# A change to a kernel

A Trainium2 kernel in raw Bass. Each change is traced through the code before it is run; then its result is given, and at the end why.

## The inputs

From the reference program:

~~~python
D_MODEL = 1024
BATCH = 1
SEQ = 256
DEPTH = 2
DEC_BATCH = 8
DEC_SEQ = 8
PAST_LEN = 2048
PAGE_SIZE = 128
N_EVEN = (DEPTH + 1) // 2
N_ODD = DEPTH // 2
NORM_EPS = 1e-6
MLA_HEADS = 8
MLA_NOPE = 64
MLA_ROPE = 32
MLA_V = 64
MLA_Q_RANK = 384
MLA_KV_RANK = 256
MLA_LAT = MLA_KV_RANK + MLA_ROPE
MLA_SCALE = (MLA_NOPE + MLA_ROPE) ** -0.5
ROPE_THETA = 10000.0
Q_BLOCK = 128
RWKV_HEADS = 8
RWKV_HEAD = 64
RWKV_DIM = RWKV_HEADS * RWKV_HEAD
RWKV_W_LORA = 64
RWKV_A_LORA = 64
RWKV_G_LORA = 128
RWKV_PROJ = 3 * RWKV_DIM + RWKV_W_LORA + RWKV_A_LORA + RWKV_G_LORA
RWKV_SPLITS = [RWKV_DIM, 2 * RWKV_DIM, 3 * RWKV_DIM, 3 * RWKV_DIM + RWKV_W_LORA, 3 * RWKV_DIM + RWKV_W_LORA + RWKV_A_LORA]
RWKV_LN_EPS = 64e-5
EVEN_IN = MLA_Q_RANK + MLA_LAT + RWKV_PROJ
EVEN_MIX = MLA_HEADS * MLA_V + RWKV_DIM
GLA_HEADS = 4
GLA_DK = 128
GLA_DV = 256
GLA_KDIM = GLA_HEADS * GLA_DK
GLA_VDIM = GLA_HEADS * GLA_DV
GLA_GATE_RANK = 16
GLA_GATE_NORM = 16.0
GLA_CHUNK = 64
D_FF = 2816
~~~

The reference program's inputs, by name, type and shape:

~~~text
x_prompt: float32 [1, 256, 1024]
x_sample: float32 [8, 8, 1024]
cache_mla: float32 [1, 160, 128, 288]
state_rwkv: float32 [1, 8, 8, 64, 64]
state_rwkv_shift: float32 [1, 8, 1792]
state_gla: float32 [1, 8, 4, 128, 256]
page_table: int32 [8, 16]
norm_mix_even: float32 [1, 1024]
norm_ffn_even: float32 [1, 1024]
w_in_even: float32 [1, 1024, 2464]
mla_q_norm: float32 [1, 384]
mla_kv_norm: float32 [1, 256]
mla_w_uq: float32 [1, 384, 768]
mla_w_uk: float32 [1, 256, 8, 64]
mla_w_uv: float32 [1, 256, 8, 64]
rwkv_mu: float32 [1, 1792]
rwkv_w0: float32 [1, 512]
rwkv_w2: float32 [1, 64, 512]
rwkv_a0: float32 [1, 512]
rwkv_a2: float32 [1, 64, 512]
rwkv_g2: float32 [1, 128, 512]
rwkv_k_k: float32 [1, 8, 64]
rwkv_k_a: float32 [1, 8, 64]
rwkv_r_k: float32 [1, 8, 64]
rwkv_ln_g: float32 [1, 8, 64]
rwkv_ln_b: float32 [1, 8, 64]
w_out_even: float32 [1, 1024, 1024]
ffn_w_gu_even: float32 [1, 1024, 5632]
ffn_w_down_even: float32 [1, 2816, 1024]
norm_mix_odd: float32 [1, 1024]
norm_ffn_odd: float32 [1, 1024]
w_in_odd: float32 [1, 1024, 3088]
gla_a2: float32 [1, 16, 512]
gla_ab: float32 [1, 512]
gla_norm: float32 [1, 4, 256]
w_out_odd: float32 [1, 1024, 1024]
moe_router: float32 [1, 1024, 8]
moe_w_gu: float32 [1, 8, 1024, 7168]
moe_w_down: float32 [1, 8, 3584, 1024]
final_norm: float32 [1024]
~~~

## The kernel

This version passes the check below. Parts that the changes do not touch are left out, as marked.

~~~python
from contextlib import ExitStack
import numpy as np
import concourse.bass as bass
from concourse import mybir
F32 = mybir.dt.float32
F32R = mybir.dt.float32r
I32 = mybir.dt.int32
ALU = mybir.AluOpType
ACT = mybir.ActivationFunctionType
AX_X = mybir.AxisListType.X
P = 128
D = 1024
DC = D // P
SEQ, NB, DS = 256, 8, 8
TOK = SEQ + NB * DS
TILES = [(0, P), (P, P), (2 * P, NB * DS)]
PAST, PAGE = 2048, 128
NPAGE = PAST // PAGE
H = 8
NOPE, ROPE, VD = 64, 32, 64
# ... lines 21 to 23 left out
RH, RD = 8, 64
# ... lines 25 to 32 left out
DFF, DFE = 2816, 3584
# ... lines 34 to 49 left out
def constants():
# ... lines 51 to 104 left out
    cols, at, parts = {}, 0, []
    for k, a in f.items():
        a = np.ascontiguousarray(a, dtype=np.float32)
        cols[k] = (at, a.shape[1])
        at += a.shape[1]
        parts.append(a)
    return cols, np.concatenate(parts, 1)
class Signal:
    def __init__(self, sem):
        self.sem, self.n = sem, 0
# ... lines 115 to 119 left out
def model(nc, A, O):
# ... lines 121 to 123 left out
    def sem(name):
        names[0] += 1
        layer_sems.append(nc.alloc_semaphore(f"{name}_{names[0]}"))
        return layer_sems[-1]
# ... lines 128 to 139 left out
    with ctx:
        CC, _ = constants()
        consts = sbuf(ctx, "consts", [P, sum(n for _, n in CC.values())])
        def C(name, rows=P, lo=0, hi=None):
            at, n = CC[name]
            return consts[0:rows, at + lo:at + (n if hi is None else hi)]
# ... lines 146 to 181 left out
        at, r_ = 0, []
        for n in (3 * NE + 3, 192, 192, 3 * NE, 3 * NE, 3 * 8, NE, 24, 24, 24, 24, 8, 4):
            r_.append(hrow[:, at:at + n])
# ... lines 185 to 195 left out
        ps = [ctx.enter_context(nc.psum_tensor(f"bank{b}", [P, 512], F32)) for b in range(8)]
# ... lines 197 to 210 left out
        class Linear:
            def __init__(self, name, tiles, banks):
                self.full, self.act, self.dve = sem(name + "_full"), sem(name + "_act"), sem(name + "_dve")
                self.tiles, self.banks = tiles, banks
                assert len(banks) % 2 == 0
            def pe(self, pe, weights, chunks, rhs, ready=None, rows=None):
                nb = len(self.banks)
                for t in range(self.tiles):
# ... lines 219 to 227 left out
            def out(self, t, rows=P):
                return ps[self.banks[t % len(self.banks)]][0:rows, 0:TOK]
            def run_act(self, s, body):
                for t in range(0, self.tiles, 2):
                    s.wait_ge(self.full, t + 1)
                    body(t).then_inc(self.act, 1)
            def run_dve(self, v, body):
                for t in range(1, self.tiles, 2):
# ... lines 236 to 249 left out
                dv(v, last)
            def pe(t):
                t.wait_ge(sq_ready, 1)
                for k in range(chunks):
                    mm = t.matmul(ps[bank][:, 0:TOK], C("ones"), scratch[:, k, :], start=(k == 0), stop=(k == chunks - 1))
                mm.then_inc(sum_ready, 1)
            def act(s):
                s.wait_ge(var_ready, 1)
                s.activation(rstd[:, :], rstd[:, :], ACT.Sqrt).then_inc(rstd_ready, 1)
            return dve, pe, act
        def product(t, out, w_hi, w_lo, x_hi, x_lo, start, stop):
# ... lines 261 to 266 stand in the diff
                ring = sbuf(st, name + "_ring", [P, NS, DC * 256])
                whi = sbuf(st, name + "_w_hi", [P, NSP, DC * 256], F32R)
                wlo = sbuf(st, name + "_w_lo", [P, NSP, DC * 256], F32R)
                xhi = sbuf(st, name + "_x_hi", [P, DC, TOK], F32R)
                xlo = sbuf(st, name + "_x_lo", [P, DC, TOK], F32R)
                landed = [sem(f"{name}_landed{i}") for i in range(NS)]
                x_split, hi_ready, split, full = (sem(f"{name}_{x}") for x in ("x_split", "hi_ready", "piece_split", "full"))
                taken = {"act": sem(name + "_act"), "dve": sem(name + "_dve")}
                before = [sum(o[4] == outs[n][4] for o in outs[:n]) for n in range(len(outs))]
                def view(buf, slot, i):
                    n = pieces[i][1]
                    return buf[:, slot, 0:DC * n].rearrange("p (c n) -> p c n", c=DC)
# ... lines 279 to 286 left out
                with nc.Block() as block:
# ... lines 288 to 295 left out
                    def _(s):
                        if norm:
                            norm[2](s)
                        for i in range(len(pieces)):
                            if i >= NSP:
                                s.wait_ge(full, sum(o[0] <= i - NSP for o in outs))
                            s.wait_ge(landed[i % NS], 16 * (i // NS + 1))
                            s.activation(view(whi, i % NSP, i), view(ring, i % NS, i), ACT.Copy).then_inc(hi_ready, 1)
# ... lines 304 to 306 left out
                    def _(v):
                        if norm:
                            norm[0](v)
                        for i in range(len(pieces)):
                            if i < 2:
                                part = slice(DC // 2 * i, DC // 2 * (i + 1))
                                dv(v, v.tensor_copy(xhi[:, part, :], src[:, part, :]))
                                v.tensor_tensor(xlo[:, part, :], src[:, part, :], xhi[:, part, :].bitcast(F32), ALU.subtract).then_inc(x_split, 1)
                            v.wait_ge(hi_ready, i + 1)
                            v.tensor_tensor(view(wlo, i % NSP, i), view(ring, i % NS, i), view(whi, i % NSP, i).bitcast(F32), ALU.subtract).then_inc(split, 1)
# ... lines 317 to 319 left out
                    def _(t):
                        if norm:
                            norm[1](t)
                        for n, (piece, at, width, tile, _, _) in enumerate(outs):
# ... lines 324 to 327 left out
                            for k in range(DC):
                                if n == 0 and k % (DC // 2) == 0:
                                    t.wait_ge(x_split, k // (DC // 2) + 1)
                                w_hi, w_lo = (view(b, piece % NSP, piece)[:, k, at:at + width] for b in (whi, wlo))
                                if tile is None:
                                    mm = product(t, shape(n), w_hi, w_lo, xhi[:, k, :], xlo[:, k, :], k == 0, k == DC - 1)
                                else:
                                    toks = slice(TILES[tile][0], TILES[tile][0] + TILES[tile][1])
                                    mm = product(t, shape(n), xhi[:, k, toks], xlo[:, k, toks], w_hi, w_lo, k == 0, k == DC - 1)
# ... lines 337 to 339 left out
        with ExitStack() as ev:
# ... lines 341 to 346 left out
            with ExitStack() as ml:
# ... lines 348 to 357 left out
                with ExitStack() as st:
                    NS, NSP, NBK = 4, 3, 6
# ... lines 360 to 363 left out
                    whi = sbuf(st, "proj_w_hi", [P, NSP, DC * 256], F32R)
                    wlo = sbuf(st, "proj_w_lo", [P, NSP, DC * 256], F32R)
                    xhi = sbuf(st, "proj_x_hi", [P, DC, TOK], F32R)
                    xlo = sbuf(st, "proj_x_lo", [P, DC, TOK], F32R)
# ... lines 368 to 373 left out
                    (turned, x_act, x_dve, vec_full, vec_ready, x_hi, x_split, sq_ready, sum_full, rt_ready, hi_ready, split, full, taken,
                     sq2_ready, sum2_full, rt2_ready) = (sem(f"proj_{x}") for x in (
                         "x_turned", "x_act", "x_dve", "vec_full", "vec_ready", "x_hi", "x_split", "sq_ready", "sum_full", "root_ready", "hi_ready",
# ... lines 377 to 382 left out
                    def piece_view(buf, slot, i):
                        n = pieces[i][1]
                        return buf[:, slot, 0:DC * n].rearrange("p (c n) -> p c n", c=DC)
                    with nc.Block() as block:
# ... lines 387 to 414 left out
                        def _(t):
                            t.wait_ge(ident_in, 16)
                            for g in range(6):
                                i, half = g // 2, g % 2
                                if half == 0:
# ... lines 420 to 423 left out
                                for c in range(4):
                                    mm = t.transpose(ps[g % 4][:, c * P:c * P + r], xtok[i][0:r, (4 * half + c) * P:(4 * half + c + 1) * P],
# ... lines 426 to 429 left out
                            for n, (piece, at, width, _) in enumerate(outs):
# ... lines 431 to 443 left out
                                for k in range(DC):
                                    if n == 0:
                                        t.wait_ge(x_split, k + 1)
                                    w_hi, w_lo = (piece_view(b, piece % NSP, piece)[:, k, at:at + width] for b in (whi, wlo))
# ... lines 448 to 455 left out
                        def _(s):
# ... lines 457 to 461 left out
                            for g in range(0, 6, 2):
                                s.wait_ge(turned, g + 1)
                                i, half = g // 2, g % 2
# ... lines 465 to 467 left out
                            def x_part(k):
                                s.activation(xhi[:, k, :], xT[:, k, :], ACT.Copy, scale=gain[:, k:k + 1]).then_inc(x_hi, 1)
                            def split_hi(i):
                                if i >= NSP:
                                    s.wait_ge(full, sum(o[0] <= i - NSP for o in outs))
                                s.wait_ge(landed[i % NS], 16 * (i // NS + 1))
                                s.activation(piece_view(whi, i % NSP, i), piece_view(ring, i % NS, i), ACT.Copy).then_inc(hi_ready, 1)
# ... lines 475 to 492 left out
                        def _(v):
                            for g in range(1, 6, 2):
                                v.wait_ge(turned, g + 1)
                                i, half = g // 2, g % 2
# ... lines 497 to 502 left out
                            def x_part(k):
                                v.wait_ge(x_hi, k + 1)
                                v.scalar_tensor_tensor(out=xlo[:, k, :], in0=xT[:, k, :], scalar=gain[:, k:k + 1], in1=xhi[:, k, :].bitcast(F32),
                                                       op0=ALU.mult, op1=ALU.subtract).then_inc(x_split, 1)
# ... lines 507 to 548 left out
                def page_rows(pair, quads):
                    rows = {}
# ... lines 551 to 565 left out
                def turn_in(t, out, pair, e):
                    quad, x, part = turn_entry(e)
                    for n in range(4):
                        page = 4 * quad + n
                        cols = slice(n * P, (n + 1) * P)
# ... lines 571 to 576 left out
                def turn_dst(e):
                    quad, x, part = turn_entry(e)
                    cols = slice(quad * 512, (quad + 1) * 512)
# ... lines 580 to 582 left out
                with ExitStack() as qs:
                    qlT = sbuf(qs, "qlT", [P, 2, H, TOK])
                    qpT = sbuf(qs, "qpT", [P, 2, TOK])
                    with ExitStack() as st:
# ... lines 587 to 606 left out
                        with nc.Block() as block:
# ... lines 608 to 630 left out
                            def _(t):
# ... lines 632 to 669 left out
                                def scores(h):
                                    if h >= 3:
                                        t.wait_ge(p_exp, h - 2)
                                    for q0, k1, at in ((0, P, 0), (P, SEQ, P)):
                                        for c in range(3):
                                            rows = slice(ROPE * (h % 4), ROPE * (h % 4) + ROPE)
# ... lines 676 to 826 left out
                with ExitStack() as st:
# ... lines 828 to 847 left out
                    with nc.Block() as block:
                        @block.sync
                        def _(sp):
                            for p in range(1, NPAIR):
                                rows = page_rows(p, (0, 1))
# ... lines 853 to 865 left out
                        def _(t):
# ... lines 867 to 905 left out
                            def values(p, n):
# ... lines 907 to 912 left out
                                for x in range(2):
                                    rows = P if n < NPAGE else 64
# ... lines 915 to 1003 left out
                        def _(s):
# ... lines 1005 to 1010 left out
                            for p in range(NPAIR):
# ... lines 1012 to 1022 left out
                                for x in range(2):
                                    rows = slice(64 * x, 64 * x + 64)
# ... lines 1025 to 1036 left out
            with ExitStack() as rk:
# ... lines 1038 to 1047 left out
                with ExitStack() as st:
# ... lines 1049 to 1079 left out
                    LEVELS = [[2, 4, 8, 16, 32], [2, 4, 8, 16, 32], [2, 4]]
# ... lines 1081 to 1084 left out
                    with nc.Block() as block:
# ... lines 1086 to 1098 left out
                        def _(v):
# ... lines 1100 to 1180 left out
                            for li in range(5):
                                tiles = [i for i in range(3) if li < len(LEVELS[i])]
# ... lines 1183 to 1238 left out
                        def _(t):
# ... lines 1240 to 1264 left out
                            for i, (lo, r) in enumerate(TILES):
                                for c in range(4):
                                    cols = slice(c * P, (c + 1) * P)
# ... lines 1268 to 1317 left out
                            for n in range(5):
# ... lines 1319 to 1321 left out
                                for c in range(4):
                                    cols = slice(c * P, (c + 1) * P)
# ... lines 1324 to 1330 left out
                            for li in range(5):
                                tiles = [i for i in range(3) if li < len(LEVELS[i])]
# ... lines 1333 to 1348 left out
                with ExitStack() as st:
# ... lines 1350 to 1380 left out
                    def _(t):
                        def head(h):
                            return slice(64 * (h % 2), 64 * (h % 2) + 64), h // 2, slice(h * RD, (h + 1) * RD)
                        def transitions(cs):
                            for pr in range(4):
                                for c in cs:
                                    for h in (2 * pr, 2 * pr + 1):
                                        hs, _, cols = head(h)
# ... lines 1389 to 1393 left out
                        def own_terms(cs):
                            for pr in range(4):
                                for c in cs:
                                    for h in (2 * pr, 2 * pr + 1):
                                        hs, _, cols = head(h)
# ... lines 1399 to 1426 left out
                        for i in range(2):
# ... lines 1428 to 1430 left out
                            for h in range(RH):
                                for c in (2 * i, 2 * i + 1):
                                    js, cols = block_of(c), slice(h * RD, (h + 1) * RD)
# ... lines 1434 to 1478 left out
                        for h in range(RH):
                            hs, pr, cols = head(h)
# ... lines 1481 to 1589 left out
        with ExitStack() as od:
            FC, GU, KG, HALF = DFF // P, DFF // 256, DC // 2, 2048
            with ExitStack() as first:
                hid = sbuf(first, "hid", [P, 2, FC, TOK], F32R)
                hhi, hlo = hid[:, 0, :, :], hid[:, 1, :, :]
            flat = sbuf(od, "hid_f32", [P, 2 * FC * TOK])[:, :]
            at, homes = 0, []
            for n in (GH * TOK, GH * TOK, DC * TOK, 3 * GV, 3 * GH * P, GH * TOK, 3 * GK, TOK, 0, GH * (SEQ // GC), GH * NB, 4):
                homes.append(flat[:, at:at + n])
                at += n
            assert at <= 2 * FC * TOK
# ... lines 1601 to 1609 left out
            assert at + GK * 2 <= 2 * FC * TOK
# ... lines 1611 to 1621 left out
            with ExitStack() as st:
                NS, NSP = 4, 3
                whi = sbuf(st, "w_hi", [P, NSP, HALF], F32R)
                wlo = sbuf(st, "w_lo", [P, NSP, HALF], F32R)
                xhi = sbuf(st, "x_hi", [P, DC, TOK], F32R)
                xlo = sbuf(st, "x_lo", [P, DC, TOK], F32R)
                dn = [(half, k, min(4, FC - k)) for half in range(2) for k in range(0, FC, 4)]
# ... lines 1629 to 1631 left out
                GU0, DN0 = 4, 4 + 2 * GU
                ODD0 = DN0 + len(dn)
# ... lines 1634 to 1636 left out
                        (ODD0 + 2, 0, P, None, kT[:, 2, :]), (ODD0 + 2, P, P, None, kT[:, 3, :])]
                outs += [(ODD0 + 3 + k // 2, k % 2 * P, P, None, qT[:, k, :]) for k in range(4)]
                outs += [(V0 + g, 0, 256, i, rowV[0:TILES[i][1], i, g * 256:(g + 1) * 256]) for g in range(4) for i in range(3)]
                outs += [(G0 + k // 2, k % 2 * P, P, None, gS[:, k, :]) for k in range(DC)]
                by_act = [o[3] is not None for o in outs]
                def size(i):
                    if i < DN0:
                        return HALF
                    return dn[i - DN0][2] * 512 if i < ODD0 else DC * odd[i - ODD0][1]
                landings = [2 if GU0 <= i < DN0 else 1 for i in range(PIECES)]
                landed = [sem(f"landed{n}") for n in range(NS)]
                (hi_ready, split, full, used, dn_full, odd_act, odd_dve, x_added, x_hi, x_split, sq_ready, sum_full, root_ready,
                 m_hi, m_split, mean_full, ysq_ready, var_full, yroot_ready, yr_ready, yr_full, yr_taken, mix_ready,
                 gate_ready, gu_free, sil_ready, prod_ready, hhi_ready, hid_ready) = (sem(x) for x in (
                     "hi_ready", "piece_split", "tile_full", "piece_used", "down_full", "odd_taken_act", "odd_taken_dve", "x_added", "x_hi", "x_split",
                     "sq_ready", "sum_full", "root_ready", "mix_hi", "mix_split", "mean_full", "ysq_ready", "var_full", "yroot_ready",
                     "yr_ready", "yr_full", "yr_taken", "mix_ready", "gate_ready", "gate_up_free", "sil_ready", "prod_ready", "hid_hi", "hid_ready"))
                ga_in, z_full, ab_ready, ln_ready, ex_in, ex_out, mm_ready, at_full, at_free, row_full, row_free, u_full, u_taken, rc_full = (sem(x) for x in (
                    "ga_in", "z_full", "absz_ready", "ln_ready", "gexp_in", "gexp_out", "gops_ready", "at_full", "at_free",
                    "grow_full", "grow_free", "update_full", "update_taken", "rstd_col_full"))
                def consumed(i):
                    if i < GU0:
                        return full, 2 * (i + 1)
                    if i < ODD0:
                        half = 0 if i < DN0 else dn[i - DN0][0]
                        if i >= DN0 and dn[i - DN0][1] + dn[i - DN0][2] == FC:
                            return dn_full, 4 * (half + 1)
                        return used, i - GU0 + 1 - half
                    return full, 8 + sum(o[0] <= i for o in outs)
                def taken(n):
                    return (odd_act, sum(by_act[:n + 1])) if by_act[n] else (odd_dve, n + 1 - sum(by_act[:n + 1]))
# ... lines 1668 to 1674 left out
                with seam:
                    @block.sync
                    def _(sp):
# ... lines 1678 to 1683 left out
                        for i in range(PIECES):
# ... lines 1685 to 1695 left out
                            if i < GU0:
                                sp.dma_start(dst.rearrange("p (c n) -> p c n", c=DC), w_out[:, :, 256 * i:256 * (i + 1)]).then_inc(landed[i % NS], 16)
                            elif i < DN0:
                                g, half = divmod(i - GU0, 2)
                                for a in range(2):
                                    sp.dma_start(dst.rearrange("p (c a n) -> p c a n", c=KG, a=2)[:, :, a, :],
                                                 w_gu[:, KG * half:KG * (half + 1), a, g * 256:(g + 1) * 256]).then_inc(landed[i % NS], 16)
                            elif i < ODD0:
                                half, k, n = dn[i - DN0]
                                sp.dma_start(dst.rearrange("p (c n) -> p c n", c=n), w_dn[:, k:k + n, 512 * half:512 * (half + 1)]).then_inc(landed[i % NS], 16)
# ... lines 1706 to 1708 left out
                            if i == ODD0 + 3:
                                sp.wait_ge(dn_full, 8)
# ... lines 1711 to 1715 left out
                    def _(t):
# ... lines 1717 to 1730 left out
                        def out_tile(m, ks):
                            w_hi, w_lo = (x[:, m // 2 % NSP, :].rearrange("p (c n) -> p c n", c=DC)[:, :, m % 2 * P:(m % 2 + 1) * P] for x in (whi, wlo))
                            for k in ks:
                                t.wait_ge(m_split, 1 if k < 4 else k - 2)
                                mm = product(t, ps[m][:, 0:TOK], w_hi[:, k, :], w_lo[:, k, :], hhi[:, k, :], hlo[:, k, :], k == 0, k == DC - 1)
                            return mm
                        for m in range(6):
# ... lines 1738 to 1740 left out
                            if m >= 4:
                                t.wait_ge(yr_taken, m - 3)
                            out_tile(m, range(4))
                            if m == 1:
                                t.wait_ge(yr_ready, 1)
                                for c in range(4):
                                    t.matmul(ps[4 + c][:, 0:TOK], C("pick")[32 * c:32 * c + 32, :], yr[32 * c:32 * c + 32, :], start=True, stop=True,
                                             tile_position=(32 * c, 0)).then_inc(yr_full, 1)
                        for m in range(6):
                            out_tile(m, range(4, DC)).then_inc(full, 1)
                        t.wait_ge(split, 4)
                        t.wait_ge(yr_taken, 4)
                        for m in range(6, DC):
                            out_tile(m, range(DC)).then_inc(full, 1)
                        for i in range(GU0, DN0):
                            g, half = divmod(i - GU0, 2)
                            t.wait_ge(split, i + 1)
# ... lines 1758 to 1773 stand in the diff
                                t.matmul(ps[7][:, 0:TOK], C("ones"), sq[:, 0, :], start=True, stop=True).then_inc(sum_full, 1)
                        for i in range(DN0, ODD0):
                            half, k0, n = dn[i - DN0]
                            t.wait_ge(split, i + 1)
# ... lines 1778 to 1790 stand in the diff
                        for n, (piece, at, width, tile, _) in enumerate(outs):
                            if n == 0 or outs[n - 1][0] != piece:
                                t.wait_ge(split, piece + 1)
                                if piece == V0 + 2:
                                    t.wait_ge(mm_ready, 1)
                                    for i, (lo, r) in enumerate(TILES):
                                        for h in range(GH):
                                            mm = t.matmul(ps[i][0:r, h * P:h * P + r], t3[:, h, lo:lo + r], t1[:, h, lo:lo + r], start=True, stop=True)
                                        mm.then_inc(at_full, 1)
                                if piece == V0 + 3:
                                    t.wait_ge(mm_ready, 2)
                                    for i, (lo, r) in enumerate(TILES):
# ... lines 1803 to 1808 left out
                            if 0 <= wave < 4:
                                pair, quad = divmod(wave, 2)
# ... lines 1811 to 1815 left out
                                for e in range(2):
                                    for q in range(4):
                                        h, js = 2 * pair + e, slice(GC * q, GC * (q + 1))
# ... lines 1819 to 1825 left out
                            w_hi, w_lo = (x[:, piece % NSP, 0:DC * w].rearrange("p (c n) -> p c n", c=DC)[:, :, at:at + width] for x in (whi, wlo))
                            for k in range(DC):
                                if n == 0:
                                    t.wait_ge(x_split, 8 + k + 1)
                                if tile is None:
                                    mm = product(t, bank[0:width, 0:TOK], w_hi[:, k, :], w_lo[:, k, :], xhi[:, k, :], xlo[:, k, :], k == 0, k == DC - 1)
                                else:
                                    lo, r = TILES[tile]
                                    mm = product(t, bank[0:r, 0:width], xhi[:, k, lo:lo + r], xlo[:, k, lo:lo + r], w_hi[:, k, :], w_lo[:, k, :], k == 0, k == DC - 1)
# ... lines 1835 to 1848 left out
                    def _(s):
                        def split_hi(i):
                            if i >= NSP:
                                s.wait_ge(*consumed(i - NSP))
                            s.wait_ge(landed[i % NS], 16 * sum(landings[i % NS:i + 1:NS]))
                            s.activation(whi[:, i % NSP, 0:size(i)], ring[:, i % NS, 0:size(i)], ACT.Copy).then_inc(hi_ready, 1)
                        def x_part(k, gain, base):
                            s.wait_ge(x_added, base + k + 1)
                            s.activation(xhi[:, k, :], xT[:, k, :], ACT.Copy, scale=gain[:, k:k + 1]).then_inc(x_hi, 1)
# ... lines 1858 to 1863 left out
                        s.activation(hhi[:, 0:4, :], mixT[:, 0:4, :], ACT.Copy).then_inc(m_hi, 1)
# ... lines 1865 to 1871 left out
                        for c in range(4, DC):
                            s.wait_ge(mix_ready, 1 + (c - 4) // 2)
                            s.activation(hhi[:, c, :], mixT[:, c, :], ACT.Copy).then_inc(m_hi, 1)
                        for i in range(3, PIECES):
# ... lines 1876 to 1878 left out
                            if i == DN0 + 8:
# ... lines 1880 to 1884 left out
                            if i == 6:
                                s.wait_ge(sum_full, 1)
                                s.activation(rstd[:, :], ps[7][:, 0:TOK], ACT.Sqrt, bias=C("eps"), scale=1.0 / D).then_inc(root_ready, 1)
                            g = (i - 8) // 2
                            if i >= 8 and i % 2 == 0 and g < GU:
                                for j in range(2):
                                    s.wait_ge(gate_ready, 2 * g + j + 1)
                                    s.activation(hT[:, 4 + j, :], hT[:, j, :], ACT.Silu).then_inc(sil_ready, 1)
                                for j in range(2):
                                    s.wait_ge(prod_ready, 2 * g + j + 1)
                                    s.activation(hhi[:, 2 * g + j, :], hT[:, 6 + j, :], ACT.Copy).then_inc(hhi_ready, 1)
# ... lines 1896 to 1898 left out
                            if i == ODD0 + 2:
                                s.wait_ge(sum_full, 2)
                                s.activation(rstd[:, :], ps[0][:, 0:TOK], ACT.Sqrt, bias=C("eps"), scale=1.0 / D).then_inc(root_ready, 1)
# ... lines 1902 to 1925 left out
                    def _(v):
                        def split_lo(i):
                            v.wait_ge(hi_ready, i + 1)
                            v.tensor_tensor(wlo[:, i % NSP, 0:size(i)], ring[:, i % NS, 0:size(i)], whi[:, i % NSP, 0:size(i)].bitcast(F32),
# ... lines 1930 to 1932 left out
                        def x_part(k, gain, base):
                            v.wait_ge(x_hi, base + k + 1)
                            v.scalar_tensor_tensor(out=xlo[:, k, :], in0=xT[:, k, :], scalar=gain[:, k:k + 1], in1=xhi[:, k, :].bitcast(F32),
                                                   op0=ALU.mult, op1=ALU.subtract).then_inc(x_split, 1)
# ... lines 1937 to 1945 left out
                        def chain(wave):
                            pair, quad = divmod(wave, 2)
# ... lines 1948 to 1961 left out
                        v.tensor_tensor(hlo[:, 0:4, :], mixT[:, 0:4, :], hhi[:, 0:4, :].bitcast(F32), ALU.subtract).then_inc(m_split, 1)
                        split_lo(0)
                        v.wait_ge(yroot_ready, 1)
                        v.reciprocal(yr, yr).then_inc(yr_ready, 1)
                        split_lo(1)
                        for c in (0, 2):
                            for d in range(c, c + 2):
                                v.wait_ge(yr_full, d + 1)
                                v.scalar_tensor_tensor(out=yc[:, d, :], in0=yc[:, d, :], scalar=V("rwkv_ln_g", d), in1=ps[4 + d][:, 0:TOK],
                                                       op0=ALU.mult, op1=ALU.mult).then_inc(yr_taken, 1)
                            v.wait_ge(yr_taken, c + 2)
                            dv(v, v.tensor_tensor(yc[:, c:c + 2, :], yc[:, c:c + 2, :], bonus_b[:, c:c + 2, :], ALU.add))
                            v.tensor_tensor(y[:, c:c + 2, :], yc[:, c:c + 2, :], gT[:, c:c + 2, :], ALU.mult).then_inc(mix_ready, 1)
                            if c == 0:
                                split_lo(2)
                        for c in range(4, DC):
                            v.wait_ge(m_hi, c - 2)
                            v.tensor_tensor(hlo[:, c, :], mixT[:, c, :], hhi[:, c, :].bitcast(F32), ALU.subtract).then_inc(m_split, 1)
                        for i in range(3, PIECES):
# ... lines 1981 to 1992 left out
                            if gated:
                                b = 4 * (g % 2)
                                v.wait_ge(used, 2 * (g + 1))
                                for j in range(2):
                                    v.tensor_tensor(hT[:, j, :], ps[b + 2 * j][:, 0:TOK], rstd[:, :], ALU.mult).then_inc(gate_ready, 1)
                                for j in range(2):
                                    v.tensor_tensor(hT[:, 2 + j, :], ps[b + 2 * j + 1][:, 0:TOK], rstd[:, :], ALU.mult).then_inc(gu_free, 1)
                            if i == DN0 + 8:
                                for m in range(4):
                                    v.wait_ge(dn_full, m + 1)
# ... lines 2003 to 2006 left out
                            if i == ODD0 + 3:
                                v.wait_ge(root_ready, 2)
# ... lines 2009 to 2016 left out
                            if i == 6:
                                v.wait_ge(root_ready, 1)
                                dv(v, v.reciprocal(rstd[:, :], rstd[:, :]))
                            if gated:
                                v.wait_ge(gu_free, 2 * (g + 1))
                                for j in range(2):
                                    v.wait_ge(sil_ready, 2 * g + j + 1)
                                    v.tensor_tensor(hT[:, 6 + j, :], hT[:, 4 + j, :], hT[:, 2 + j, :], ALU.mult).then_inc(prod_ready, 1)
                                for j in range(2):
                                    n = 2 * g + j
                                    v.wait_ge(hhi_ready, n + 1)
                                    v.tensor_tensor(hlo[:, n, :], hT[:, 6 + j, :], hhi[:, n, :].bitcast(F32), ALU.subtract).then_inc(hid_ready, 1)
                            if i == ODD0:
                                for m in range(4, DC):
                                    v.wait_ge(dn_full, m + 1)
# ... lines 2032 to 2087 left out
            used, jobs_ready = sem("pieces_used"), sem("jobs_ready")
# ... lines 2089 to 2102 left out
            (sel_ready, gate_ready, xg_full, x_ready, list_full, list_copied, list_ready, sil_ready, h_ready, hid_ready, y_ready) = (
                sem(f"moe_{x}") for x in ("sel_ready", "gate_ready", "gathered", "x_ready", "list_full", "list_copied", "list_ready", "silu_ready",
# ... lines 2105 to 2124 left out
            with ExitStack() as st:
                NS, NSP = 4, 3
                ring2 = sbuf(st, "out_ring", [P, NS, DC * P])
                whi = sbuf(st, "out_w_hi", [P, NSP, DC * P], F32R)
                wlo = sbuf(st, "out_w_lo", [P, NSP, DC * P], F32R)
# ... lines 2130 to 2164 left out
                with nc.Block() as block:
                    @block.sync
                    def _(sp):
# ... lines 2168 to 2179 left out
                        sp.wait_ge(mix_ready, 6)
# ... lines 2181 to 2199 left out
                        def load_job(e, j, base, first_piece):
                            gu, dn = expert_weights(e)
                            for i in range(first_piece, M_PIECES):
# ... lines 2203 to 2208 left out
                                sp.wait_ge(used, M_PIECES * j + (M_PIECES * base + i + 1 + wrap))
# ... lines 2210 to 2261 left out
                    def _(t):
# ... lines 2263 to 2320 left out
                        for m in range(DC):
# ... lines 2322 to 2324 left out
                            for k in range(DC):
                                if m == 0 and k % 4 == 0:
                                    t.wait_ge(m_split, 5 + k // 4)
                                w_hi, w_lo = (x[:, m % NSP, k * P:(k + 1) * P] for x in (whi, wlo))
# ... lines 2329 to 2347 left out
                        def rows(n):
# ... lines 2349 to 2366 left out
                        t.sem_inc(used, NSM)
# ... lines 2368 to 2386 left out
                        def job(j, base):
# ... lines 2388 to 2405 left out
                            def landed_piece(i):
                                t.wait_ge(m_landed[slot(i)], 16 * (USES[i % NSM] * j + STATIC * M_PIECES // NSM + i // NSM + 1) if looped
                                          else 16 * ((M_PIECES * j + i) // NSM + 1))
                            def slot(i):
                                return i % NSM if looped else (M_PIECES * j + i) % NSM
                            for i in range(FIRST_DN):
                                g, a, k = piece_of(i)
                                landed_piece(i)
                                if g == 1 and k == 0:
                                    t.wait_ge(sil_ready if a == 0 else h_ready, count(2, 1))
                                mm = products(x_in, [3 * a, 3 * a + 1, 3 * a + 2], k, 0, slot(i), 0, quarter(g), k == 0, k == DC - 1,
                                              before=(lambda s_: first(a, g, k, s_)))
                                mm.then_inc(used, 1)
# ... lines 2419 to 2423 left out
                                if i in (7, 8, 9) and not again:
                                    if i == 7:
                                        t.wait_ge(gate_ready, 1)
# ... lines 2427 to 2435 left out
                            t.wait_ge(sil_ready, count(2, 2))
                            t.wait_ge(list_ready, count(1, 2))
                            for d in range(FT // 2):
                                i = FIRST_DN + d
                                landed_piece(i)
                                if d in (0, DC):
                                    t.wait_ge(hid_ready, count(2, d // DC + 1))
                                for q in range(2):
                                    mm = products(m_h, DB, 2 * d + q, 0, slot(i), q * D, D // 4, d == 0 and q == 0, d == FT // 2 - 1 and q == 1)
                                mm.then_inc(used, 1)
# ... lines 2446 to 2452 left out
                    def _(s):
                        def split_hi(i):
                            if i >= NSP:
                                s.wait_ge(full, i - NSP + 1)
                            s.wait_ge(landed[i % NS], 16 * (i // NS + 1))
                            s.activation(whi[:, i % NSP, :], ring2[:, i % NS, :], ACT.Copy).then_inc(hi_ready, 1)
                        def mix_hi(n):
                            s.wait_ge(mix_ready, n + 1)
# ... lines 2461 to 2473 left out
                        s.activation(root[:, 0:8], ssq[:, 0:8], ACT.Sqrt, bias=C("eps"), scale=1.0 / DV).then_inc(root_ready, 1)
# ... lines 2475 to 2483 left out
                        s.activation(root[:, 8:10], ssq[:, 8:10], ACT.Sqrt, bias=C("eps"), scale=1.0 / DV).then_inc(root_ready, 1)
# ... lines 2485 to 2793 left out
~~~

## The check

Each version is built for the chip and then run in the instruction-level simulator with its race detector on. The run must end, and the outputs must be finite and agree with the reference within bounds. A version can fail by a data race, a semaphore race, a deadlock, NaN or inf, wrong values, a read of memory that it has not written, or a refusal by the build. The simulator fills memory that was never written with NaN and refuses most reads of bytes that still belong to an earlier tile.

## Change 1, to the kernel above

~~~diff
--- before.py
+++ after.py
@@ -261,6 +261,13 @@
             t.matmul(out, w_hi, x_hi, start=start, stop=False)
             t.matmul(out, w_hi, x_lo, start=False, stop=False)
             return t.matmul(out, w_lo, x_hi, start=False, stop=stop)
+        def two_halves(t, lower, upper, start, stop, both=False):
+            for p in range(3):
+                made = []
+                for rows, (out, w_hi, w_lo, x_hi, x_lo) in ((slice(0, 64), lower), (slice(64, P), upper)):
+                    w, x = (w_hi, w_hi, w_lo)[p], (x_hi, x_lo, x_hi)[p]
+                    made.append(t.matmul(out, w[rows], x[rows], start=start and p == 0, stop=stop and p == 2))
+            return made if both else made[1]
         def projection(name, w_dram, pieces, outs, src, norm=None):
             NS, NSP, NBK = 4, 3, 8
             with ExitStack() as st:
@@ -1758,16 +1765,19 @@
                             if half == 0 and g >= 2:
                                 t.wait_ge(gu_free, 2 * (g - 1))
                             w_hi, w_lo = (x[:, i % NSP, :].rearrange("p (c a n) -> p c a n", c=KG, a=2) for x in (whi, wlo))
-                            for j in range(2):
-                                for a in range(2):
-                                    if g == 1 and half == 0 and j == a == 1:
-                                        t.wait_ge(root_ready, 1)
-                                    for q in range(KG):
-                                        k = KG * half + q
-                                        if g == 0:
-                                            t.wait_ge(x_split, k + 1)
-                                        mm = product(t, ps[4 * (g % 2) + 2 * j + a][:, 0:TOK], w_hi[:, q, a, j * P:(j + 1) * P], w_lo[:, q, a, j * P:(j + 1) * P],
-                                                     xhi[:, k, :], xlo[:, k, :], k == 0, k == DC - 1)
+                            for n in range(4):
+                                if g == 1 and half == 0 and n == 1:
+                                    t.wait_ge(root_ready, 1)
+                                for q in range(KG):
+                                    k = KG * half + q
+                                    if g == 0 and n == 0:
+                                        t.wait_ge(x_split, k + 1)
+                                    tiles = []
+                                    for o in (n, (n + 2) % 4):
+                                        j, a = divmod(o, 2)
+                                        cols = slice(j * P, (j + 1) * P)
+                                        tiles.append((ps[4 * (g % 2) + o][:, 0:TOK], w_hi[:, q, a, cols], w_lo[:, q, a, cols], xhi[:, k, :], xlo[:, k, :]))
+                                    mm = two_halves(t, *tiles, k == 0 and n < 2, k == DC - 1 and n >= 2)
                             mm.then_inc(used, 1)
                             if i == GU0:
                                 t.wait_ge(sq_ready, 1)
@@ -1778,13 +1788,16 @@
                             if half == 0:
                                 t.wait_ge(gu_free, 2 * (GU - 1))
                                 t.wait_ge(hid_ready, k0 + n)
-                            for m in range(4):
+                            for slot in range(4):
                                 for q in range(n):
                                     k = k0 + q
-                                    cols = slice(512 * q + P * m, 512 * q + P * (m + 1))
-                                    mm = product(t, ps[4 * (1 - half) + m][:, 0:TOK], whi[:, i % NSP, cols], wlo[:, i % NSP, cols],
-                                                 hhi[:, k, :], hlo[:, k, :], k == 0, k == FC - 1)
-                                if k0 + n == FC:
+                                    tiles = []
+                                    for m in ((1, 3, 0, 2)[slot], (0, 2, 1, 3)[slot]):
+                                        cols = slice(512 * q + P * m, 512 * q + P * (m + 1))
+                                        tiles.append((ps[4 * (1 - half) + m][:, 0:TOK], whi[:, i % NSP, cols], wlo[:, i % NSP, cols], hhi[:, k, :], hlo[:, k, :]))
+                                    lower, mm = two_halves(t, *tiles, k == 0 and slot < 2, k == FC - 1 and slot >= 2, both=True)
+                                if k0 + n == FC and slot >= 2:
+                                    lower.then_inc(dn_full, 1)
                                     mm.then_inc(dn_full, 1)
                             if k0 + n < FC:
                                 mm.then_inc(used, 1)
~~~

### Trace

1. The hunks, in order.
 - Hunk 1 adds `two_halves`: six matmuls that contract 64 partitions each, alternating rows 0:64 into one output and rows 64:128 into another. It returns the last upper matmul, or both last ones.
 - Hunk 2 (gate/up, pieces GU0..DN0-1) turns `j, a` into `n` with tile pair `(n, (n + 2) % 4)`. It touches banks `4*(g%2)+o`, the `root_ready` and `x_split` waits, start/stop, and `used`.
 - Hunk 3 (down) turns `m` into `slot` with pairs from (1,3,0,2) and (0,2,1,3). It touches banks `4*(1-half)+m`, start/stop, and `dn_full`.

2. Operands of `two_halves`. `w_hi[:, q, a, cols]` is [128, 128] and `xhi[:, k, :]` is [128, 320]; `w[rows]` and `x[rows]` take 64 partitions from 0 or 64. Both operands of one matmul use the same rows. The output is [128, 320] fp32, 1280 bytes, inside one 2 KiB bank. The TensorE page of the Trainium skill puts a row tile where the operands start, at 0/32/64/96, so 0 and 64 are legal starts. Dtypes are unchanged F32R. The terms are hi·hi, hi·lo, lo·hi, as in `product`. This closes.

3. Does each gate/up bank receive both halves of every k, with one start? Take g = 0.
 - n=0: lower bank 0, upper bank 2.
 - n=1: lower 1, upper 3.
 - n=2: lower 2, upper 0.
 - n=3: lower 3, upper 1.
 Every bank gets one lower and one upper pass over the four q. With half=0, k runs 0..3, and start is true only at k=0, n<2, p=0: bank 0 by its lower tile, bank 2 by its upper, bank 1 by lower, bank 3 by upper. At n=2 start is False, so bank 2 accumulates. With half=1, k runs 4..7 and no start occurs; stop falls at k=7, n>=2, p=2, once per bank, after its other half. M=128 touches all four quadrants, so the start clears exactly that bank's bits. The sums are complete, and the mapping o = 2j + a with `divmod(o, 2)` keeps the columns and the gate/up plane that DVE reads at `ps[b + 2 * j]` and `ps[b + 2 * j + 1]`.

4. Can two row tiles meet in one bank? The PSUM page warns that different row tiles must not access the same bank at once. Within a pair, the banks differ by two. Bank 2 is written by upper in n=0 and by lower in n=2; the 24 matmuls of n=1 stand between. Bank 0 goes from upper in n=2 to lower in the next piece's n=0, with n=3 between. The TensorE page states that matmuls start and end in program order, so the earlier tile's write has ended. Every adjacent pass is separated in this way; closed.

5. `root_ready`. At g=1, half=0, `ps[7]` was guarded at j=a=1, o=3. Now o=3 first appears as the upper tile of n=1, and the wait is at `n == 1`, before its first matmul; n=0 writes banks 4 and 6. ACT reads `ps[7]` at `i == 6` after `sum_full` 1, which PE gives after piece 4, so no cycle appears: PE's stop in piece 6 needs only that earlier signal. Closed.

6. `x_split` and the first writes. The wait now stands only at n=0. The counter only grows, and n=0 waits for each k of the half (1..4, then 5..8), so later n have their xhi/xlo. Operands close.
 The banks are another matter. At g=0 the old order wrote bank 0 alone while waiting 1..4 and touched banks 1..3 only after `x_split` reached 4. Now k=0 of n=0 writes bank 2 with start after `x_split` 1. Bank 2 holds an out tile that DVE must add to xT. Is that read finished?
 The printed chain is `x_split` 1 from DVE `x_part(0)`, which waits `x_hi` 1, which waits `x_added` 1. This proves tile 0 drained. For tile 2, if DVE issues its add before `x_part(0)`, VectorE's strict FIFO puts the read first. If adds and parts alternate, `x_split` 1 does not order the bank 2 read before the write.
 The deciding lines, in 1981 to 1992, are left out. The visible residual blocks of the same shape, at `i == DN0 + 8` and `i == ODD0`, loop over four tiles at a time under `dn_full`, but their bodies are hidden too. The printed lines neither show the race nor exclude it.

7. Bank release in later g. For g=1, banks 4..7 come after piece 5 has waited `x_split` 8, so all eight adds are done. For g>=2 `gu_free` 2*(g-1) covers all four banks of g-2: `gate_ready` reads precede the two `gu_free` reads in DVE's queue. At g=2 it needs 2, and at g=10 it needs 18. The whole bank group is released before n=0, so the changed order of banks does not matter there. `used` rises once per piece on the last upper matmul; the last lower one ended before it by program order, so ACT cannot overwrite whi early. Closed.

8. Down loop. Slot 0: lower m=1, upper m=0. Slot 1: lower 3, upper 2. Slot 2: lower 0, upper 1. Slot 3: lower 2, upper 3. Start at k=0, slot<2 reaches all four once; stop at k=21, slot>=2 closes all four. For half=0, banks 4..7 were last used by g=9, freed by `gu_free` 20 = 2*(GU-1) with GU=11. For half=1, banks 0..3 were g=10's; the last half-0 piece waited `hid_ready` 22, which follows those reads. The final piece has k0=20, n=2, so slot 1 still puts 12 matmuls between the row tiles of one bank. Closed.

9. `dn_full` order. In the final piece, slot 2's lower matmul signals m=0 and its upper m=1; slot 3 signals m=2 and m=3. DVE waits `m + 1` before tile m. At count 1, bank 4's upper half (slot 0) and lower half (slot 2) are both done; the upper matmul still running writes bank 5. Four increments per half meet `4 * (half + 1)` in `consumed`, the fourth on the very last matmul. `lower.then_inc` is called after the upper matmul was built, but it attaches to lower's own instruction, as each returned instruction takes its increment. Before the final piece, `mm.then_inc(used, 1)` takes the last upper matmul. Counts agree.

10. Weighing. Sums, starts, stops, bank spacing between row tiles, `root_ready`, `gu_free`, `used` and `dn_full` all close on printed lines. The riskiest new access is the write of bank 2 at the first gate/up step after `x_split` 1. It is safe if the unseen DVE block adds tiles 0..2 before its first `x_part`; otherwise `x_split` 1 does not exclude a PSUM race. No printed line shows such a race. The forecast is a pass, with B the likeliest failure.

Verdict before the run: it passes the check (chance of passing: 66 in 100).

### Result

The version failed with a data race.

~~~text
PsumBankConflict: PSUM bank conflict (core 0): PE WRITE(bank2) and the earlier PE WRITE(bank2) both use PSUM bank 2, partitions 0-31, and nothing orders them: the earlier instruction is PE instruction #2884 and engine PE is only synchronized with PE instructions through #2788. PSUM collision: two Tensor Engine matmuls from different row tiles (stationary operands at SBUF partitions 64 and 0, tiling mode 64x128) write the same PSUM bank quadrant (partitions 0-127 and 0-127) without ordering. The PE array runs different row tiles of one tiling mode concurrently; on trn2 this is NRT error 1004 (PSUM_COLLISION) at 4 or more fp32 columns per matmul and silently wrong sums at 1-2 columns.
Prior Instruction I-6758 :  PE Matmult out=[dt.float32@bank2_set:[[512, 128], [1, 320]]] in=[dt.float32r@x_hi_282_set+164800:[[2560, 64], [1, 320]], dt.float32r@w_lo_281_set+396928:[[6144, 64], [1, 128]]] start_tensor_calc=False stop_tensor_calc=False tile_size=(64, 128) tile_position=(64, 0) 
Current Instruction I-6783 :  PE Matmult out=[dt.float32@bank2_set:[[512, 128], [1, 320]]] in=[dt.float32r@x_hi_282_set:[[2560, 64], [1, 320]], dt.float32r@w_hi_280_set+2176:[[6144, 64], [1, 128]]] start_tensor_calc=False stop_tensor_calc=False tile_size=(64, 128) tile_position=(0, 0) 
~~~

## Trying a fix

Both lines of the message concern bank2. I-6758 is the upper tile (partition 64) of piece 4, n=0, q=3, p=2; its w_lo remainder 3712 is 2048+3*512+128. I-6783 is the lower tile at n=2, q=0, p=0: w_hi 2176 is 2048+128. The `n=1` pass supplies 24 matmuls between them but no wait, and PE is only synchronized with itself through #2788, before #2884. The pair `(n, (n + 2) % 4)` set it off. Passes two apart, across pieces of one bank group too, need a completion wait, and the down loop has the same slip. A new count on each pass's last upper matmul, with `used` for pass 3, supplies it two passes later; a wait in every matmul pair would be needless.

~~~diff
--- before.py
+++ after.py
@@ -1662,4 +1662,13 @@
                     "ga_in", "z_full", "absz_ready", "ln_ready", "gexp_in", "gexp_out", "gops_ready", "at_full", "at_free",
                     "grow_full", "grow_free", "update_full", "update_taken", "rstd_col_full"))
+                pass_done = sem("pass_done")
+                def other_rows(t, i, n, again):
+                    base = 3 * (i - GU0) - (0 if i < DN0 else dn[i - DN0][0])
+                    if n >= 2:
+                        t.wait_ge(pass_done, base + n - 1)
+                    elif again and n == 0:
+                        t.wait_ge(pass_done, base)
+                    elif again:
+                        t.wait_ge(*consumed(i - 1))
                 def consumed(i):
                     if i < GU0:
@@ -1767,4 +1776,5 @@
                             w_hi, w_lo = (x[:, i % NSP, :].rearrange("p (c a n) -> p c a n", c=KG, a=2) for x in (whi, wlo))
                             for n in range(4):
+                                other_rows(t, i, n, half == 1)
                                 if g == 1 and half == 0 and n == 1:
                                     t.wait_ge(root_ready, 1)
@@ -1779,4 +1789,6 @@
                                         tiles.append((ps[4 * (g % 2) + o][:, 0:TOK], w_hi[:, q, a, cols], w_lo[:, q, a, cols], xhi[:, k, :], xlo[:, k, :]))
                                     mm = two_halves(t, *tiles, k == 0 and n < 2, k == DC - 1 and n >= 2)
+                                if n < 3:
+                                    mm.then_inc(pass_done, 1)
                             mm.then_inc(used, 1)
                             if i == GU0:
@@ -1790,4 +1802,5 @@
                                 t.wait_ge(hid_ready, k0 + n)
                             for slot in range(4):
+                                other_rows(t, i, slot, k0 > 0)
                                 for q in range(n):
                                     k = k0 + q
@@ -1797,4 +1810,6 @@
                                         tiles.append((ps[4 * (1 - half) + m][:, 0:TOK], whi[:, i % NSP, cols], wlo[:, i % NSP, cols], hhi[:, k, :], hlo[:, k, :]))
                                     lower, mm = two_halves(t, *tiles, k == 0 and slot < 2, k == FC - 1 and slot >= 2, both=True)
+                                if slot < 2 or (slot == 2 and k0 + n < FC):
+                                    mm.then_inc(pass_done, 1)
                                 if k0 + n == FC and slot >= 2:
                                     lower.then_inc(dn_full, 1)
~~~

Every change of row tile on a bank now follows a completion wait. Counts rise by 3 per piece and by 2 in a half's last down piece, so the second half subtracts one: 66+15+2 is 83, as is 3*28-1. New accumulation groups are ordered through `gu_free` or `hid_ready`. Each wait names an earlier matmul, so no cycle arises. One extra semaphore and the unseen residual reads from step 6 remain as risks, but both look small. Chance of passing: 86 in 100.

The patched version passed the check.

The run confirms the row-tile order and leaves room for the added semaphore; no chip ran it. The patch cures the fault and keeps all of the change. It gives up only the freedom of a pass to start before the pass two earlier has completed. No run tested the down-loop waits alone. "New accumulation groups are ordered through `gu_free` or `hid_ready`" leaves out g=0 and g=1, which rest on the `x_split` and `split` waits and, for `ps[7]`, on `root_ready`. For the residual reads of the banks this also depends on DVE lines that are left out.

## Why change 1 failed

The deciding rule is on the PSUM page of the Trainium skill: different row tiles must not write one bank at once, and software must synchronize them. The check takes a wait or an explicit drain as that order, not a place further back in the TensorE queue. Before the change both loops used `product`, which contracted all 128 rows, so within them a bank met no second row tile.

Chip: unclear. A real overlap gives error 1004, yet the TensorE page's in-order matmul ends suggest that 24 intervening matmuls leave this pair no overlap. Not run.

The trace in hindsight. Step 4 went wrong. It asked the right question and counted the 24 matmuls correctly, then closed with "the earlier tile's write has ended". The TensorE page's ordered starts and ends do not say that one matmul ends before the next starts; it shows row tiles starting about 4 ns apart. Distance in the queue was taken for an order that the check accepts. The printed loop shows no wait on a PE increment between n=0 and n=2 of `i == GU0`, which was enough to forecast a failure.

Step 8 repeats the error for the down loop, down to the 12 matmuls of one slot in its final piece. Step 10 counted the bank spacing among what closes, then named the bank 2 write after `x_split` 1 as the riskiest access; the message reports a PE-against-PE pair instead. The patched version adds nothing for that DVE read, keeps the same `x_split` waits, and passed. The counts in steps 3 and 9 stand.

To carry over. When matmuls from different row tiles of one tiling mode write the same quadrant of one PSUM bank, find the semaphore wait, direct or through another engine, or the explicit drain that puts the earlier write's completion before the later write; matmuls in between on the TensorE queue are not accepted as ordering.
